# A change to a kernel

A Trainium2 kernel in raw Bass. Each change is traced through the code before it is run; then its result is given, and at the end why.

## The inputs

From the reference program:

~~~python
D_MODEL = 1024
BATCH = 1
SEQ = 512
DEPTH = 2
HEAD_DIM = 64
RET_HEADS = 8
DIL_HEADS = 8
SB_HEADS = D_MODEL // HEAD_DIM
RET_WIDTH = RET_HEADS * HEAD_DIM
DIL_WIDTH = DIL_HEADS * HEAD_DIM
SB_WIDTH = SB_HEADS * HEAD_DIM
HYB_IN = 4 * RET_WIDTH + 3 * DIL_WIDTH
D_FF = 2816
BLOCK = 128
RET_CHUNK = 128
RET_ROPE_THETA = 10000.0
ROPE_THETA = 500000.0
ROPE_DIM = HEAD_DIM // 4
DILATED_PATTERNS = ((128, 1), (512, 4), (2048, 16))
NORM_EPS = 1e-6
GN_EPS = 1e-5
N_EVEN = (DEPTH + 1) // 2
N_ODD = DEPTH // 2
MIX_WIDTH = D_MODEL
POOL_WIDTH = D_MODEL // 2
POOL_WINDOWS = (2, 4, 8, 16)
POOL_GROUPS = len(POOL_WINDOWS)
POOL_GC = POOL_WIDTH // POOL_GROUPS
NSA_HEADS = (MIX_WIDTH - POOL_WIDTH) // HEAD_DIM
KV_GROUPS = 2
HEADS_PER_GROUP = NSA_HEADS // KV_GROUPS
N_BRANCH = 3
CMP_LEN = 32
CMP_STRIDE = 16
SEL_LEN = 64
SEL_TOPN = 16
WINDOW = 512
Q_BLOCK = 128
D_FF_2 = 4 * D_MODEL
ROPE_THETA_2 = 10000.0
EPS = 1e-6
NEG = -1e30
FORCED_SCORE = 1e4
def setup_inputs(seed=0):
    out = dict(first_inputs(seed))
    for name, value in second_inputs(seed + 1).items():
        if name != "x":
            out[name + "_2"] = value
    return out
def setup_inputs(seed=0):
    import zlib
    import numpy as np
    out = dict(_drawn_inputs(seed))
    spreads = {}
    factors = {'ffn1_norm': 3.903,
     'ffn2_norm': 5.185,
     'ret_gn': 6.666,
     'final_norm': 2.67,
     'b_mod_2': 2.736,
     'norm1_2': 6.794,
     'q_norm_2': 8.0,
     'k_norm_2': 8.0}
    for name, (base, spread) in spreads.items():
        noise = np.random.default_rng([zlib.crc32(name.encode()), seed]).standard_normal(out[name].shape)
        drawn = base * np.exp(spread * noise) if base else spread * noise
        out[name] = __import__('jax').numpy.asarray(drawn.astype(out[name].dtype))
    for name, factor in factors.items():
        out[name] = (out[name] * factor).astype(out[name].dtype)
    return out
~~~

## The kernel

This version passes the check below. Parts that the changes do not touch are left out, as marked.

~~~python
import numpy as np
import concourse.bass as bass
from concourse import mybir
from contextlib import ExitStack
ALIGN = 64
F32, F32R = mybir.dt.float32, mybir.dt.float32r
ALU = mybir.AluOpType
ACT = mybir.ActivationFunctionType
AX = mybir.AxisListType
T = 512
KT = 8
RING = 4
AHEAD = 3
# ... lines 14 to 22 left out
    def up(self, key, by=1):
        self.count += by
        if not self.counted:
            assert key not in self.at, key
            self.at[key] = self.count
        assert self.at[key] == self.count
        return self.sem, by
# ... lines 30 to 34 left out
    def then_inc(self, sem, by):
        return self
# ... lines 37 to 39 left out
    def wait_ge(self, sem, value):
        if self.passed.get(sem, 0) < value:
            self.passed[sem] = value
            if self.eng is not None:
                self.eng.wait_ge(sem, value)
# ... lines 45 to 52 left out
    def activation(self, o, a, f, **kw):
        return self.eng.activation(o, a, f, **kw) if self.eng is not None else Blank()
    def tensor_tensor(self, o, a, b, f):
        return self.eng.tensor_tensor(o, a, b, f) if self.eng is not None else Blank()
    def scalar_tensor_tensor(self, o, a, s, b, f, g):
        return self.eng.scalar_tensor_tensor(o, a, s, b, f, g) if self.eng is not None else Blank()
    def tensor_scalar(self, o, a, s, t, f, g=None):
        if self.eng is None:
            return Blank()
        return self.eng.tensor_scalar(o, a, s, t, f) if g is None else self.eng.tensor_scalar(o, a, s, t, f, g)
# ... lines 63 to 82 left out
        self.src, self.pooled = [], set()
    def add(self, ap, size, pooled=False):
# ... lines 85 to 89 left out
    steps, folds = [], [(c, k) for c in range(6) for k in range(9)]
# ... lines 91 to 127 left out
    before = gate_up(0, None)
    before = gate_up(1, before)
    down(0, before)
    before = gate_up(2, None)
# ... lines 132 to 144 left out
    steps = []
# ... lines 146 to 202 left out
    steps += [("add", 1, 7), ("tile", 7)]
# ... lines 204 to 211 left out
    steps = []
# ... lines 213 to 220 left out
    def out(half, d, add=None):
# ... lines 222 to 257 left out
    steps += [("add", 1, 7), ("tile", 7)]
    return steps
def plan_nsa(stream, w, wo):
    at = [0]
    steps = []
# ... lines 263 to 265 left out
    def dense(*step):
        u = add_unit()
        steps.extend([step + (u,), ("load", u + AHEAD)])
# ... lines 269 to 282 left out
    dense("kv", 1)
    steps += [("pool", 0), ("u evac", 1), ("squeeze", 1)]
    dense("kv", 2)
    steps += [("narrow", 0), ("narrow", 1), ("u fine", 1)]
    dense("kv", 3)
    steps += [("pool", 1)]
    dense("pooled", 2)
    steps += [("u evac", 2), ("kc turn",), ("kv norm",)]
    dense("q", 0)
    steps += [("kv evac", t) for t in range(4)]
    dense("q", 1)
    steps += [("u fine", 2)]
# ... lines 295 to 334 stand in the diff
    steps = []
    def up(p, before):
        t0 = 0
        if p == 0:
            four = [stream.add(w1[t], 1024) for t in range(4)]
            steps.extend([("load", four[3]), ("mean",)] + [("scale", d) for d in range(KT)] + [("first", four)])
            for t in range(3):
                steps.extend([("load", four[3] + 1 + t), ("evac", 0, t)])
            t0, before = 4, (0, 3)
        for t in range(t0, 8):
            u = stream.add(w1[8 * p + t], 1024)
            steps.extend([("up", p, t, u), ("load", u + AHEAD)])
            if before:
                steps.append(("evac",) + before)
            before = (p, t)
        return before
# ... lines 351 to 365 left out
    before = up(0, None)
    before = up(1, before)
    down(0, before)
    before = up(2, None)
    down(1, before)
    before = up(3, None)
# ... lines 372 to 374 left out
def two_block_kernel(nc, ins, out):
    with ExitStack() as ctx:
# ... lines 377 to 392 left out
        ps = ctx.enter_context(nc.psum_tensor("ps", [128, 8, T], F32))
# ... lines 394 to 402 left out
        small = sb("small", [128, 18, 16])
# ... lines 404 to 420 left out
        tmp = sb("tmp", [128, slots, T], offset=slots_at)
# ... lines 422 to 424 left out
        def B(b):
            return ps[:, b, :]
        def S(i):
            return tmp[:, i, :]
# ... lines 429 to 439 left out
        steps = {
            F1_0: plan_ffn(stream, ins["f1i"][0], ins["f1o"][0]),
            HYB: plan_hyb(stream, ins["hyb"], ins["hybo"]),
            F2_0: plan_ffn(stream, ins["f2i"][0], ins["f2o"][0]),
            F1_1: plan_ffn(stream, ins["f1i"][1], ins["f1o"][1]),
            STICK: plan_stick(stream, ins["sb"], ins["sbo"]),
# ... lines 446 to 465 left out
        unit = signal("pe_unit")
# ... lines 467 to 469 left out
        h_hi, h_lo = signal("act_h_hi"), signal("dve_h_lo")
# ... lines 471 to 477 left out
        v_up, v_mid = signal("act_v"), signal("dve_v_mid")
# ... lines 479 to 484 left out
        turn, tee_a, tee_v, val = signal("pe_turn"), signal("act_tee"), signal("dve_tee"), signal("pe_val")
# ... lines 486 to 496 left out
        n_sq, n_var, n_rs, n_new, n_nrm, n_sn, n_rot = (signal("act_n_sq"), signal("dve_n_var"), signal("act_n_rs"),
# ... lines 498 to 504 left out
        squeeze, sig_ex, sil_up, narrow, vc_up, kc_t, kc_up = (
            signal("pe_squeeze"), signal("act_sig"), signal("dve_sil"), signal("pe_narrow"), signal("act_vc"),
            signal("pe_kc_turn"), signal("act_kc"))
        cmp_mm, cmp_low, cmp_ex, cmp_den, cmp_mask, cmp_p, cmp_turn, pc_up = (
# ... lines 509 to 516 left out
        Z = {HYB: [region(tmp[:, 42:46, :], S(46))] * 2,
             STICK: [region(tmp[:, 40:44, :], S(44))],
             NSA_0: [region(tmp[:, 38:42, :], S(42)), region(tmp[:, 43:47, :], S(47))]}
        Z[NSA_1] = Z[NSA_0]
# ... lines 521 to 524 left out
        DIL_BIAS, NSA_BIAS = S(47), S(35)
# ... lines 526 to 534 left out
        vsw = tmp[:, 22:24, :].rearrange("p a (b c) -> p (a b) c", b=2)
# ... lines 536 to 548 left out
        def heads(ap):
            return ap.rearrange("p (h d) -> p h d", d=64)
        def kv_tmp(t):
            return heads(tmp[:, 42 + t, 0:256]), heads(tmp[:, 42 + t, 256:512])
        def q_tmp(t):
            return heads(S((46, 47, 48, 49)[t])), heads(S(36 + t % 2))
# ... lines 555 to 574 left out
        unit_at, bank_of = {}, {}
# ... lines 576 to 625 left out
        STICK_BANKS = ((6, 7), (2, 3), (4, 5))
# ... lines 627 to 629 left out
        def small_at(what, n):
            if what == "q":
                return small[:, 3 + 2 * n:5 + 2 * n, :].rearrange("p a c -> p (a c)")
            return small[:, n, 0:16] if what == "kv" else small[:, 9 + n, 0:2]
        def pe_program(pe):
# ... lines 635 to 749 left out
            def hyb(s):
                for step in steps[s]:
# ... lines 752 to 766 left out
                    elif kind == "score":
# ... lines 768 to 771 left out
                        if i < 4:
                            for g, group in enumerate(GROUPS):
                                bs = ((6, 7), (4, 5), (2, 3))[g]
# ... lines 775 to 783 left out
                        else:
                            for g, js in enumerate(((0,), (1, 3), (2,))):
                                bs = ((2, 3), (4, 5), (2, 3))[g]
# ... lines 787 to 843 left out
            def stick(s):
                for step in steps[s]:
# ... lines 846 to 861 left out
                    elif kind == "ch":
# ... lines 863 to 868 left out
                        bs = STICK_BANKS[g]
# ... lines 870 to 935 left out
            def nsa(s):
                for step in steps[s]:
# ... lines 938 to 944 left out
                    elif kind in ("kv", "q"):
                        _, j, u = step
                        b0 = 0 if kind == "kv" else 4
# ... lines 948 to 954 stand in the diff
                        product(3, u, h_of(s), range(KT), True, True).then_inc(*unit.up(u))
                        free[3] = [(gate_row, s)]
                    elif kind == "turn kv":
# ... lines 958 to 960 left out
                        pe.wait_ge(*n_rot[s, "kv", t])
# ... lines 962 to 974 left out
                    elif kind == "turn q":
                        t = step[1]
                        b = 4 + t
                        pe.wait_ge(*n_rot[s, "q", t])
# ... lines 979 to 1052 left out
                    elif kind == "A":
# ... lines 1054 to 1057 left out
                        for g, group in enumerate(GROUPS):
                            bs = ((2, 3), (4, 5), (6, 7))[g]
# ... lines 1060 to 1150 left out
        def act_program(act):
# ... lines 1152 to 1215 left out
            def scale(s, d):
                l, half = (s - NSA_0) // 2, (s - NSA_0) % 2
                act.wait_ge(*mod_done[2 * l + half, 1])
                parts = HALVES if d == 0 else WHOLE
                for n, c in enumerate(parts):
                    act.wait_ge(*h_scaled[s, d, n])
                    i = act.activation(hh[:, d, c], S(scaled_slots(d)[0])[:, c], ACT.Identity,
                                       scale=mod[:, l, 3 * half + 1, d:d + 1], bias=mod[:, l, 3 * half, d:d + 1])
                    if n == len(parts) - 1:
                        i.then_inc(*h_hi.up((s, d)))
# ... lines 1226 to 1251 left out
            def hyb(s):
                for step in steps[s]:
# ... lines 1254 to 1258 left out
                    elif kind == "v evac":
# ... lines 1260 to 1262 left out
                        for t in range(4):
                            act.activation((vd, vr)[half][:, t, :], B(4 * half + t), ACT.Copy,
                                           scale=rstd_t[:, 2 * t:2 * t + 1]).then_inc(*v_up.up((s, half, t)))
# ... lines 1266 to 1281 left out
                    elif kind == "score" and step[1] < 4:
                        i = step[1]
                        act.table(EXP)
                        for group in GROUPS:
                            for t in group:
                                for hd in range(2):
                                    z = block_of(Z[s][0], hd, 3 - t)
                                    st = small[:, i % 2, 8 * hd:8 * hd + 8]
# ... lines 1290 to 1318 left out
            def stick(s):
                for step in steps[s]:
# ... lines 1321 to 1325 left out
                    elif kind == "v evac":
                        half = step[1]
                        act.wait_ge(*rstd_t_up[s])
                        act.wait_ge(*unit[unit_at[s, "v", half]])
                        for t in range(4):
                            act.activation(vs[:, t, half * T:(half + 1) * T], B(4 * half + t), ACT.Copy,
                                           scale=rstd_t[:, 2 * t:2 * t + 1]).then_inc(*v_up.up((s, half, t)))
# ... lines 1333 to 1335 left out
                    elif kind == "ch":
# ... lines 1337 to 1340 left out
                        for hd in range(2):
                            if g == 2 or i:
                                act.wait_ge(*s_take[(i, 0, hd) if g == 2 else (i - 1, 1, hd) if g else (i - 1, 2, hd)])
                            act.activation(tmp[:, 25 + 2 * (g % 2) + hd, 0:w], ps[:, STICK_BANKS[g][hd], 0:w], ACT.Sigmoid,
                                           scale=-1.0).then_inc(*s_stay.up((i, g, hd)))
                    elif kind == "turn":
# ... lines 1347 to 1349 left out
                        for n in (0, 2, 4):
                            act.wait_ge(*turn[s, i, n])
                            o = TEE[s][0][:, 512 * n:512 * n + 512] if n < 4 else TEE[s][1]
                            act.activation(o, B((2, 3, 4, 5, 1)[n]), ACT.Copy).then_inc(*tee_a.up((s, i, n)))
# ... lines 1354 to 1357 left out
            def nsa(s):
                for step in steps[s]:
                    kind = step[0]
                    if kind == "load":
                        weights(step[1])
                    elif kind == "mean":
                        norm_halves(s)
                    elif kind == "scale":
# ... lines 1366 to 1384 stand in the diff
                        act.wait_ge(*t_kv[s, t])
                        act.activation(kTh[:, :, t * 128:(t + 1) * 128], ps[:, b, 0:256].rearrange("p (n t) -> p n t", t=128),
                                       ACT.Copy).then_inc(*kt_hi.up((s, t)))
                    elif kind == "gate row":
                        act.wait_ge(*unit[unit_at[s, "gates"]])
                        act.wait_ge(*t_kv[s, 0])
                        act.activation(gate_row_s[0:32, :], ps[0:32, 3, :], ACT.Copy).then_inc(*gate_row.up(s))
                    elif kind == "gate turn":
                        act.wait_ge(*gate_t_mm[s])
                        act.activation(gate_s[:, :].rearrange("p (t c) -> p t c", c=24),
                                       ps[:, 1, 0:128].rearrange("p (t c) -> p t c", c=32)[:, :, 0:24], ACT.Exp,
                                       scale=-1.0).then_inc(*gate_ex.up(s))
                    elif kind == "copies":
                        kv = step[1]
                        b = 4 + kv
                        act.wait_ge(*unit[unit_at[s, "window", kv]])
                        if kv:
                            act.wait_ge(*win_add[s, 0, 1])
                        for g in range(2):
                            src = ps[64 * g:64 * g + 64, b, :]
                            act.activation(tmp[0:64, 43 + g, :], src, ACT.Copy)
                            act.activation(tmp[64:128, 43 + g, 0:511], src[:, 1:512], ACT.Copy).then_inc(*win_copy.up((s, kv, g)))
                    elif kind == "squeeze":
                        kv = step[1]
                        act.wait_ge(*squeeze[s, kv])
                        act.wait_ge(*h_lo[s, 7])
                        act.activation(tmp[ROWS[kv], SIL, 256:320], ps[ROWS[kv], 4 + kv, 0:64], ACT.Exp,
                                       scale=-1.0).then_inc(*sig_ex.up((s, kv)))
                    elif kind == "turn q":
                        t = step[1]
                        act.wait_ge(*t_q[s, t])
                        act.activation(qT[:, :, t * 128:(t + 1) * 128],
                                       B(4 + t).rearrange("p (n t) -> p n t", t=128),
                                       ACT.Copy).then_inc(*qt_up.up((s, t)))
                    elif kind == "split":
# ... lines 1420 to 1425 left out
                        act.activation(Sr(49), qT[:, i, :], ACT.Copy).then_inc(*qk_hi.up((s, i, 0)))
                    elif kind == "narrow":
                        kv = step[1]
                        act.wait_ge(*narrow[s, kv])
                        if kv:
                            act.activation(vcmp, ps[:, 5, 0:128], ACT.Copy).then_inc(*vc_up.up(s))
                        else:
                            act.wait_ge(*squeeze[s, 1])
                            act.activation(tmp[0:32, 29, 0:128], ps[0:32, 4, 0:128], ACT.Square).then_inc(*n_sq.up((s, "kc", 0)))
                            norm_root(s, "kc")
                    elif kind == "kc turn":
                        act.wait_ge(*kc_t[s])
                        act.wait_ge(*win_zero[s])
                        for g in range(2):
                            i = act.activation(kcT[ROWS[g], 32 * g:32 * g + 32], ps[ROWS[g], 5, 0:32], ACT.Copy)
                        i.then_inc(*kc_up.up(s))
                    elif kind == "u evac":
                        g = step[1]
                        act.wait_ge(*unit[unit_at[s, "pooled", g]])
                        if g:
                            act.wait_ge(*u_mm[s, g - 1])
                        act.activation(ssum[:, :], B(bank_of[unit_at[s, "pooled", g]]), ACT.Copy).then_inc(*u_up.up((s, g)))
                    elif kind == "pool":
                        g = step[1]
                        act.wait_ge(*u_mm[s, g])
# ... lines 1451 to 1457 stand in the diff
                        for g in range(2):
                            act.activation(S(36 + g), B(g), ACT.Copy).then_inc(*pc_up.up((s, g)))
                    elif kind == "A":
                        c = step[1]
                        for group in GROUPS:
                            for t in group:
                                for hd in range(2):
                                    z = block_of(Z[s][c % 2], hd, 3 - t)
                                    st = small[:, 16 + c % 2, 8 * hd:8 * hd + 8]
                                    act.wait_ge(*low[s, c, t, hd])
                                    act.activation(z, z, ACT.Exp, scale=-1.0, bias=st[:, t:t + 1],
                                                   accum_out=st[:, 4 + t:5 + t]).then_inc(*ex.up((s, c, t, hd)))
                    elif kind == "B":
# ... lines 1471 to 1475 left out
                        for n in (0, 2, 4):
                            act.wait_ge(*turn[s, c, n])
                            o = TEE[s][0][:, 512 * n:512 * n + 512] if n < 4 else TEE[s][1]
                            act.activation(o, B((2, 3, 4, 5, 6)[n]), ACT.Copy).then_inc(*tee_a.up((s, c, n)))
                    elif kind == "C" and step[1] % 2:
                        mix(s, 4 + step[1] // 2, 1, val[s, step[1]])
            def norm_root(s, what):
                rows = slice(0, 32) if what == "kc" else slice(0, 128)
                v, z = (small_at(what, n)[rows] for n in range(2))
                act.wait_ge(*n_var[s, what])
                act.activation(z, v, ACT.Ln).then_inc(*n_rs.up((s, what, 0)))
                act.wait_ge(*n_rs[s, what, 0])
                act.activation(z, z, ACT.Exp, scale=-0.5).then_inc(*n_rs.up((s, what, 1)))
# ... lines 1489 to 1526 left out
        def dve_program(dve):
# ... lines 1528 to 1551 left out
            def norm(s):
# ... lines 1553 to 1592 left out
            def ffn(s):
                for step in steps[s]:
# ... lines 1595 to 1605 left out
                    elif kind == "evac":
# ... lines 1607 to 1610 left out
                        for m, o in enumerate((i, j)):
                            u = unit_at[s, ("gate", "up")[m], p, t]
# ... lines 1613 to 1617 left out
                    elif kind == "add":
                        _, p, d = step
                        add(s, p, d, unit_at[s, "down", p, d], 0.5, p == 2)
# ... lines 1621 to 1634 stand in the diff
            def hyb(s):
                shuf_r = [(i + 16) % 32 for i in range(32)]
                shuf_d = [(i + 8) % 16 if i < 16 else i for i in range(32)]
                for step in steps[s]:
                    kind = step[0]
                    if kind == "load":
# ... lines 1641 to 1643 left out
                    elif kind == "norm":
                        norm(s)
                        norm_t(s)
                    elif kind == "v evac" and step[1] == 1:
                        for t in range(4):
                            v3, mu = heads(vr[:, t, :]), small[:, 2 + t, 0:8]
                            dve.wait_ge(*v_up[s, 1, t])
# ... lines 1651 to 1668 left out
                    elif kind == "split":
# ... lines 1670 to 1673 left out
                    elif kind == "score" and step[1] < 4:
                        i = step[1]
                        dve.wait_ge(*tab_in["bias"]["bias"])
# ... lines 1677 to 1683 stand in the diff
                        dve.wait_ge(*ex[s, i, 1, 1])
                        dve.reciprocal(dens, dens).then_inc(*den.up((s, i)))
                        dve.wait_ge(*den[s, i])
                        for hd in range(2):
                            for t in (3, 2, 1, 0):
                                z = block_of(Z[s][0], hd, 3 - t)
                                m = dve.tensor_scalar(z, z, small[:, i % 2, 8 * hd + 4 + t:8 * hd + 5 + t], None, ALU.mult)
# ... lines 1691 to 1693 left out
                    elif kind == "score":
# ... lines 1695 to 1701 left out
                        for g, js in enumerate(((0,), (1, 3), (2,))):
                            bs = ((2, 3), (4, 5), (2, 3))[g]
# ... lines 1704 to 1803 left out
            def scale(s, d):
                l, half = (s - NSA_0) // 2, (s - NSA_0) % 2
                i, j = scaled_slots(d)
                parts = HALVES if d == 0 else WHOLE
                for n, c in enumerate(parts):
                    dve.wait_ge(*root2[s, n if d == 0 else 1])
                    if s == NSA_0:
                        m = dve.scalar_tensor_tensor(S(i)[:, c], x[:, d, c], gains[:, 6, d:d + 1], rstd[:, c], ALU.mult, ALU.mult)
                    else:
                        m = dve.tensor_tensor(S(i)[:, c], x[:, d, c], rstd[:, c], ALU.mult)
                    m.then_inc(*h_scaled.up((s, d, n)))
                for n, c in enumerate(parts):
                    dve.wait_ge(*h_scaled[s, d, n])
                    dve.tensor_scalar(S(j)[:, c], S(i)[:, c], mod[:, l, 3 * half + 1, d:d + 1], mod[:, l, 3 * half, d:d + 1],
                                      ALU.mult, ALU.add).then_inc(*h_fine.up((s, d, n)))
                dve.wait_ge(*h_fine[s, d, len(parts) - 1])
                dve.wait_ge(*h_hi[s, d])
                dve.tensor_tensor(hl[:, d, :], S(j), f32(hh[:, d, :]), ALU.subtract).then_inc(*h_lo.up((s, d)))
            def root_means(s, what, n):
                rows = slice(0, 32) if what == "kc" else slice(0, 128)
                v, z, y = (small_at(what, m)[rows] for m in range(3))
                dve.wait_ge(*n_var[s, what, "sum"])
                dve.tensor_scalar(v, v, 1.0 / 64, 1e-6, ALU.mult, ALU.add).then_inc(*n_var.up((s, what)))
                dve.wait_ge(*n_rs[s, what, 1])
                dve.tensor_tensor(y, z, z, ALU.mult).then_inc(*n_new.up((s, what, 0)))
                dve.wait_ge(*n_new[s, what, 0])
                dve.scalar_tensor_tensor(y, y, -0.5, v, ALU.mult, ALU.mult).then_inc(*n_new.up((s, what, 1)))
                dve.wait_ge(*n_new[s, what, 1])
                dve.scalar_tensor_tensor(v, y, 1.5, z, ALU.add, ALU.mult).then_inc(*n_new.up((s, what, 2)))
# ... lines 1833 to 1835 left out
            def q_table(a, t, h):
                z = qtab[:, a, t, :] if h is None else qtab[:, a, t, 32 * h:32 * h + 32]
                return z.unsqueeze(1).to_broadcast([128, 8, z.shape[1]])
# ... lines 1839 to 1843 left out
            def nsa(s):
                l = (s - NSA_0) // 2
                for step in steps[s]:
                    kind = step[0]
                    if kind == "load":
# ... lines 1849 to 1851 left out
                    elif kind == "scale":
                        scale(s, step[1])
                    elif kind == "x scale" and s == NSA_0:
                        dve.wait_ge(*k_up[1, "exp"])
                        for d in range(KT):
                            dve.scalar_tensor_tensor(x[:, d, :], x[:, d, :], gains[:, 6, d:d + 1], ssum2[:, :], ALU.mult,
                                                     ALU.mult).then_inc(*h_scaled.up(("x", d)))
                    elif kind in ("kv norm", "q norm"):
# ... lines 1860 to 1871 stand in the diff
                        src = heads(ps[:, t, 0:256])
                        r = small_at("kv", 0)[:, 4 * t:4 * t + 4]
                        dve.wait_ge(*n_new[s, "kv", 2])
                        dve.tensor_tensor(n, src, r.unsqueeze(2).to_broadcast([128, 4, 64]), ALU.mult).then_inc(*n_nrm.up((s, "kv", t)))
                        dve.wait_ge(*n_nrm[s, "kv", t])
                        dve.wait_ge(*tabs_up[s, "k"])
                        for h in range(2):
                            m = dve.tensor_tensor(pairs(sn[:, :, 32 * h:32 * h + 32]), pairs(n[:, :, 32 - 32 * h:64 - 32 * h]),
                                                  kv_table(1, t, h), ALU.mult)
                        m.then_inc(*n_sn.up((s, "kv", t)))
# ... lines 1882 to 1903 stand in the diff
                        cols = slice(t * 128, (t + 1) * 128)
                        dve.wait_ge(*kt_hi[s, t])
                        dve.tensor_tensor(kTl[:, :, cols], ps[:, b, 0:256].rearrange("p (n t) -> p n t", t=128), f32(kTh[:, :, cols]),
                                          ALU.subtract).then_inc(*kt_lo.up((s, t)))
                    elif kind == "gate turn":
# ... lines 1909 to 1912 left out
                    elif kind == "copies":
# ... lines 1914 to 1917 left out
                        for g in range(2):
                            w_ = tmp[:, 43 + g, :].rearrange("p (n s) -> p n s", s=16)
                            dve.wait_ge(*win_copy[s, kv, g])
                            for hf in range(2):
                                src = w_[:, hf:hf + 31, :].rearrange("p n (j two) -> p j n two", two=2)[:, :, :, 0]
# ... lines 1923 to 1949 left out
                    elif kind == "narrow" and step[1] == 0:
                        t, sn = heads(tmp[0:32, 29, 0:128]), heads(tmp[0:32, 29, 128:256])
                        v = small_at("kc", 0)[0:32]
                        dve.wait_ge(*n_sq[s, "kc", 0])
                        dve.tensor_reduce(v, t, AX.X, ALU.add).then_inc(*n_var.up((s, "kc", "sum")))
                        root_means(s, "kc", 2)
                        dve.wait_ge(*n_new[s, "kc", 2])
                        dve.tensor_tensor(t, heads(ps[0:32, 4, 0:128]), v.unsqueeze(2).to_broadcast([32, 2, 64]),
                                          ALU.mult).then_inc(*n_nrm.up((s, "kc", 0)))
                        dve.wait_ge(*n_nrm[s, "kc", 0])
# ... lines 1960 to 1962 left out
                        m.then_inc(*n_sn.up((s, "kc", 0, 0)))
                        dve.wait_ge(*n_sn[s, "kc", 0, 0])
                        dve.tensor_tensor(t, t, c_table(0, None), ALU.mult).then_inc(*n_sn.up((s, "kc", 0)))
# ... lines 1966 to 1970 left out
                    elif kind == "u fine":
# ... lines 1972 to 1976 left out
                        dve.wait_ge(*u_pool[s, g, 0])
                        dve.tensor_tensor(cur[:, 0:16], cur[:, 0:16], ssum[:, 0:16], ALU.subtract)
                        dve.scalar_tensor_tensor(cur[:, 16:T], cur[:, 16:T], 0.5 ** (g + 1), ssum[:, 16:T], ALU.mult,
# ... lines 1980 to 2002 stand in the diff
                        dve.reciprocal(dn, dn).then_inc(*cmp_den.up((s, n, "rec")))
                        dve.wait_ge(*cmp_den[s, n, "rec"])
                        dve.wait_ge(*gate_fin[s, 1])
                        dve.tensor_tensor(dn.rearrange("p (t h) -> p t h", h=8), dn.rearrange("p (t h) -> p t h", h=8),
                                          gate_t[:, 2 * n:2 * n + 2, 0, :], ALU.mult).then_inc(*cmp_den.up((s, n, "gate")))
                        dve.wait_ge(*cmp_den[s, n, "gate"])
                        dve.wait_ge(*cmp_mask[s, n])
                        dve.tensor_tensor(p3, p3, dn.unsqueeze(2).to_broadcast([128, 16, 32]), ALU.mult).then_inc(*cmp_p.up((s, n)))
                    elif kind == "A":
                        c = step[1]
                        dve.wait_ge(*tab_in["causal"][s])
                        if c >= 2:
# ... lines 2015 to 2022 stand in the diff
                        dens = dens_of(16 + c % 2)
                        dve.wait_ge(*ex[s, c, 1, 1])
                        dve.reciprocal(dens, dens).then_inc(*den.up((s, c, 0)))
# ... lines 2026 to 2062 left out
            for d in range(KT):
                dve.wait_ge(*h_hi[F1_0, d])
                dve.scalar_tensor_tensor(hl[:, d, :], x[:, d, :], gains[:, 0, d:d + 1], f32(hh[:, d, :]), ALU.mult,
                                         ALU.subtract).then_inc(*h_lo.up((F1_0, d)))
# ... lines 2067 to 2078 left out
        def pool_program(pool):
# ... lines 2080 to 2173 left out
            def nsa(s):
# ... lines 2175 to 2188 left out
                for step in steps[s]:
                    kind = step[0]
                    if kind == "kv evac":
                        t = step[1]
                        n, sn = kv_tmp(t)
                        pool.wait_ge(*n_sn[s, "kv", t])
                        z = ktab[:, :, 0, t, :].unsqueeze(2).to_broadcast([128, 2, 2, 64])
                        n4 = n.rearrange("p (a h) d -> p a h d", a=2)
                        pool.tensor_tensor(n4, n4, z, ALU.mult).then_inc(*n_rot.up((s, "kv", t, 0)))
                        pool.wait_ge(*n_rot[s, "kv", t, 0])
                        pool.tensor_tensor(n, n, sn, ALU.add).then_inc(*n_rot.up((s, "kv", t)))
                    elif kind == "q evac":
                        t = step[1]
                        n, sn = q_tmp(t)
                        pool.wait_ge(*n_sn[s, "q", t])
                        pool.tensor_tensor(n, n, sn, ALU.add).then_inc(*n_rot.up((s, "q", t)))
                    elif kind == "narrow" and step[1] == 0:
                        t, sn = heads(tmp[0:32, 29, 0:128]), heads(tmp[0:32, 29, 128:256])
                        pool.wait_ge(*n_sn[s, "kc", 0])
                        pool.tensor_tensor(t, t, sn, ALU.add).then_inc(*n_rot.up((s, "kc", 0)))
                    elif kind == "u evac":
# ... lines 2210 to 2213 left out
                        if g == 1:
                            pool.wait_ge(*h_lo[s, KT - 1])
                        if g == 3:
                            pool.wait_ge(*t_kv[s, 3])
                        chain, end = pool_ends(g)
                        for n, (cur, to, sh) in enumerate(chain):
                            if n:
# ... lines 2221 to 2227 stand in the diff
                            p3 = S(36 + n)[:, 256 * t:256 * t + 256].rearrange("p (h n) -> p h n", n=32)
                            mc = cmpmask[:, 128 + 64 * n + 32 * t:160 + 64 * n + 32 * t].unsqueeze(1).to_broadcast([128, 8, 32])
                            m = pool.tensor_tensor(p3, p3, mc, ALU.mult)
                        m.then_inc(*cmp_mask.up((s, n)))
                    elif kind == "soft":
                        c = step[1]
                        pool.wait_ge(*den[s, c])
                        for hd in range(2):
                            for t in (3, 2, 1, 0):
                                z = block_of(Z[s][c % 2], hd, 3 - t)
                                m = pool.tensor_scalar(z, z, small[:, 16 + c % 2, 8 * hd + 4 + t:8 * hd + 5 + t], None, ALU.mult)
# ... lines 2239 to 2263 left out
        def sp_program(sp):
            def weights(u):
                if u >= units:
                    return
                src, n = stream.src[u]
# ... lines 2269 to 2386 left out
def pack(w):
    k, n = w.shape
    return np.ascontiguousarray(w.reshape(k // 128, 128, n // 128, 128).transpose(2, 1, 0, 3).reshape(n // 128, 128, k))
# ... lines 2390 to 2439 left out
def lay(inp):
# ... lines 2441 to 2456 left out
    for kind, p in HYB_UNITS:
# ... lines 2458 to 2466 left out
    a["sbo"] = pack(inp["sb_w_out"][0])
# ... lines 2468 to 2470 left out
    nsa, small = [], []
    for l in range(2):
        w = inp["w_in_2"][l]
        u, q, kv, g = w[:, :512], w[:, 512:1024].reshape(1024, 8, 64), w[:, 1024:1792], w[:, 1792:]
        q = q[:, hp].reshape(1024, 512)
        kc, ks, kw, vc, vs, vw = [kv[:, i * 128:(i + 1) * 128] for i in range(6)]
        g = g.reshape(1024, 8, 3).transpose(0, 2, 1).reshape(1024, 24)
# ... lines 2478 to 2484 stand in the diff
        small.append(np.concatenate([pe, w2, psc, a["_ctab"], np.tile(a["_inv_count"], (128, 1))], 1))
    a["nsa"], a["nsa_small"] = np.stack(nsa), np.stack(small)
    del a["_ctab"], a["_inv_count"]
# ... lines 2488 to 2492 left out
    a["mixo"] = np.stack([pack(w[rows]) for w in inp["w_out_2"]])
    a["ff1"] = np.stack([pack(w) for w in inp["w_ff1_2"]])
    a["ff2"] = np.stack([pack(w) for w in inp["w_ff2_2"]])
# ... lines 2496 to 2515 left out
~~~

## The check

Each version is built for the chip and then run in the instruction-level simulator with its race detector on. The run must end, and the outputs must be finite and agree with the reference within bounds. A version can fail by a data race, a semaphore race, a deadlock, NaN or inf, wrong values, a read of memory that it has not written, or a refusal by the build. The simulator fills memory that was never written with NaN and refuses most reads of bytes that still belong to an earlier tile.

## Change 1, to the kernel above

~~~diff
--- before.py
+++ after.py
@@ -295,40 +295,44 @@
     dense("q", 2)
     steps += [("pool", 2), ("turn kv", 0), ("turn kv", 1)]
     dense("q", 3)
-    steps += [("turn kv", 2), ("turn kv", 3)]
+    steps += [("turn kv", 2), ("turn kv", 3), ("q squares",)] + [("q evac", t) for t in range(4)]
+    dense("pooled", 3)
+    steps += [("u evac", 3), ("turn q", 0), ("turn q", 1), ("q norm",)]
     dense("gates")
-    steps += [("gate row",), ("q norm",), ("q evac", 0), ("q evac", 1)]
-    dense("pooled", 3)
-    steps += [("gate turn",), ("u evac", 3), ("q evac", 2), ("q evac", 3)]
-    steps += [("turn q", t) for t in range(4)] + [("split", 0), ("cmp", 0)]
+    steps += [("gate row",), ("turn q", 2), ("turn q", 3), ("gate turn",), ("split", 0), ("cmp", 0), ("u fine", 3),
+              ("pool", 3)]
     halves = [(d, 0, 4) for d in range(KT)]
     early = [(d, 4, 2) for d in range(KT)]
     for c in range(11):
         if 1 <= c <= 8:
             steps.append(("soft", c - 1))
         if c == 1:
-            steps += [("u fine", 3), ("pool", 3), ("cmp", 1)]
+            steps += [("cmp p", 0), ("cmp", 1)]
         if c >= 3:
             steps.append(("C", c - 3))
         if 2 <= c < 10:
             steps.append(("B", c - 2))
-        if c == 2:
-            steps.append(("pc",))
         outs([halves.pop(0) for _ in range((0, 2, 2, 1, 1, 1, 1, 0, 0, 0, 0)[c])])
         outs([early.pop(0) for _ in range((0, 0, 0, 0, 0, 0, 0, 2, 2, 2, 2)[c])])
+        if c == 2:
+            steps += [("cmp p", 1), ("pc",)]
         if c < 8:
             steps.append(("A", c))
             if c % 2 == 1 and c < 7:
                 steps.append(("split", c // 2 + 1))
+    late = []
     for d in range(KT):
         u = stream.add(wo[d, :, 6 * 128:8 * 128], 256)
         steps.append(("out", d, 6, 2, u))
         if d:
             steps.append(("add", d - 1, 6))
-        steps.append(("load", u + AHEAD))
+        if d + AHEAD < KT:
+            steps.append(("load", u + AHEAD))
+        else:
+            late.append(("load", u + AHEAD))
         if d:
             steps.append(("tile", d - 1))
-    steps += [("add", KT - 1, 6), ("tile", KT - 1)]
+    steps += [("add", KT - 1, 6), ("tile", KT - 1)] + late
     assert not halves and not early
     return steps
 def plan_rel(stream, w1, w2):
@@ -948,7 +952,10 @@
                         tokens(s, j, u, [b0 + t for t in range(4)])
                         if j == 3:
                             for t in range(4):
-                                free[b0 + t] = [(n_nrm, (s, kind, t))] + ([(v_up, (s, 0, t))] if kind == "kv" else [])
+                                if kind == "kv":
+                                    free[b0 + t] = [(n_nrm, (s, "kv", t)), (v_up, (s, 0, t))]
+                                else:
+                                    free[b0 + t] = [(n_sn, (s, "q", t)), (n_sq, (s, "q", t))]
                     elif kind == "gates":
                         u = step[1]
                         claim(3)
@@ -1366,19 +1373,20 @@
                         scale(s, step[1])
                     elif kind == "tile":
                         tile(s + 1, step[1])
-                    elif kind in ("kv norm", "q norm"):
-                        what = kind[:-5]
-                        act.wait_ge(*unit[unit_at[s, "v", int(what == "q")]])
+                    elif kind == "kv norm":
+                        act.wait_ge(*unit[unit_at[s, "v", 0]])
                         act.wait_ge(*win_add[s, 1, 1])
-                        n, b0, o = (256, 0, 0) if what == "kv" else (512, 4, 4)
                         for t in range(4):
-                            if what == "q" and t == 0:
-                                act.wait_ge(*h_lo[s, 7])
-                            dst = tmp[:, 42 + t, 0:n] if what == "kv" else S(46 + t)
-                            act.activation(dst, ps[:, b0 + t, 0:n], ACT.Square).then_inc(*n_sq.up((s, what, t)))
-                            if what == "kv":
-                                act.activation(vsw[:, t, :], ps[:, t, 256:512], ACT.Copy).then_inc(*v_up.up((s, 0, t)))
-                        norm_root(s, what)
+                            act.activation(tmp[:, 42 + t, 0:256], ps[:, t, 0:256], ACT.Square).then_inc(*n_sq.up((s, "kv", t)))
+                            act.activation(vsw[:, t, :], ps[:, t, 256:512], ACT.Copy).then_inc(*v_up.up((s, 0, t)))
+                        norm_root(s, "kv")
+                    elif kind == "q squares":
+                        act.wait_ge(*unit[unit_at[s, "v", 1]])
+                        act.wait_ge(*n_rot[s, "kv", 3])
+                        for t in range(4):
+                            act.activation(S(38 + t), B(4 + t), ACT.Square).then_inc(*n_sq.up((s, "q", t)))
+                    elif kind == "q norm":
+                        norm_root(s, "q")
                     elif kind == "turn kv":
                         t = step[1]
                         b = (1, 2)[t % 2]
@@ -1451,7 +1459,7 @@
                         act.activation(a0h[:, g, :], B(POOL_BANK[g]), ACT.Copy, scale=pscale[:, g:g + 1]).then_inc(*a_hi.up((s, 0, g)))
                     elif kind == "cmp":
                         n = step[1]
-                        act.wait_ge(*cmp_low[s, n, 1])
+                        act.wait_ge(*cmp_low[s, n, 2])
                         act.activation(S(36 + n), S(36 + n), ACT.Exp).then_inc(*cmp_ex.up((s, n)))
                     elif kind == "pc":
                         act.wait_ge(*cmp_turn[s])
@@ -1621,14 +1629,14 @@
             def mix_lo(s, slot, src):
                 dve.wait_ge(*a_hi[s, 0, slot])
                 dve.tensor_tensor(a0l[:, slot, :], src, f32(a0h[:, slot, :]), ALU.subtract).then_inc(*a_lo.up((s, 0, slot)))
-            def low_scores(s, i, g, z, st, bs, bias):
+            def low_scores(s, i, g, z, st, bs, bias, scale):
                 dve.wait_ge(*score[s, i, g])
                 for t in GROUPS[g]:
                     n = (t + 1) * 128
                     c = PSCOL[3 - t]
                     for hd in range(2):
                         dve.tensor_tensor_reduce(out=block_of(z, hd, 3 - t), in0=ps[:, bs[hd], c:c + n], in1=bias[:, T - n:T],
-                                                 scale=-0.125, scalar=1e30, op0=ALU.add, op1=ALU.min,
+                                                 scale=scale(t, hd), scalar=1e30, op0=ALU.add, op1=ALU.min,
                                                  accum_out=small[:, st, 8 * hd + t:8 * hd + t + 1]).then_inc(*low.up((s, i, t, hd)))
             def dens_of(st):
                 return small[:, st, :].rearrange("p (h c) -> p h c", c=8)[:, :, 4:8]
@@ -1677,7 +1685,8 @@
                         if i:
                             dve.wait_ge(*turn[s, i - 1, 4])
                         for g in range(3):
-                            low_scores(s, i, g, Z[s][0], i % 2, ((6, 7), (4, 5), (2, 3))[g], DIL_BIAS)
+                            low_scores(s, i, g, Z[s][0], i % 2, ((6, 7), (4, 5), (2, 3))[g], DIL_BIAS,
+                                       lambda t, hd: -0.125)
                     elif kind == "soft":
                         i = step[1]
                         dens = dens_of(i % 2)
@@ -1860,12 +1869,15 @@
                         what = kind[:-5]
                         v = small_at(what, 0)
                         for t in range(4):
-                            src = kv_tmp(t)[0] if what == "kv" else q_tmp(t)[0]
+                            src = kv_tmp(t)[0] if what == "kv" else heads(S(38 + t))
                             n = src.shape[1]
                             dve.wait_ge(*n_sq[s, what, t])
                             m = dve.tensor_reduce(v[:, n * t:n * t + n], src, AX.X, ALU.add)
                         m.then_inc(*n_var.up((s, what, "sum")))
                         root_means(s, what, 4 * n)
+                        if what == "q":
+                            dve.wait_ge(*n_new[s, "q", 2])
+                            dve.tensor_scalar(v, v, -0.125, None, ALU.mult).then_inc(*n_new.up((s, "q", 3)))
                     elif kind == "kv evac":
                         t = step[1]
                         n, sn = kv_tmp(t)
@@ -1882,22 +1894,18 @@
                     elif kind == "q evac":
                         t = step[1]
                         n, sn = q_tmp(t)
-                        r = small_at("q", 0)[:, 8 * t:8 * t + 8]
-                        dve.wait_ge(*n_new[s, "q", 2])
-                        dve.tensor_tensor(n, heads(B(4 + t)), r.unsqueeze(2).to_broadcast([128, 8, 64]),
-                                          ALU.mult).then_inc(*n_nrm.up((s, "q", t)))
-                        dve.wait_ge(*n_nrm[s, "q", t])
+                        q = heads(B(4 + t))
+                        dve.wait_ge(*unit[unit_at[s, "v", 1]])
+                        dve.wait_ge(*h_lo[s, KT - 1])
                         dve.wait_ge(*tabs_up[s, "q"])
                         if t >= 2:
                             dve.wait_ge(*n_rot[s, "q", t - 2])
                         else:
                             dve.wait_ge(*narrow[s, 1])
                         for h in range(2):
-                            m = dve.tensor_tensor(sn[:, :, 32 * h:32 * h + 32], n[:, :, 32 - 32 * h:64 - 32 * h], q_table(1, t, h),
-                                                  ALU.mult)
-                        m.then_inc(*n_sn.up((s, "q", t, 0)))
-                        dve.wait_ge(*n_sn[s, "q", t, 0])
-                        dve.tensor_tensor(n, n, q_table(0, t, None), ALU.mult).then_inc(*n_sn.up((s, "q", t)))
+                            dve.tensor_tensor(sn[:, :, 32 * h:32 * h + 32], q[:, :, 32 - 32 * h:64 - 32 * h], q_table(1, t, h),
+                                              ALU.mult)
+                        dve.tensor_tensor(n, q, q_table(0, t, None), ALU.mult).then_inc(*n_sn.up((s, "q", t)))
                     elif kind == "turn kv":
                         t = step[1]
                         b = (1, 2)[t % 2]
@@ -1980,23 +1988,32 @@
                                                  ALU.subtract).then_inc(*u_pool.up((s, g)))
                     elif kind == "cmp":
                         n = step[1]
-                        b = 1
-                        p = S(36 + n)
-                        p3 = p.rearrange("p (h n) -> p h n", n=32)
-                        mx, dn = small[:, 12 + n, :], small[:, 14 + n, :]
+                        p3 = S(36 + n).rearrange("p (h n) -> p h n", n=32)
+                        mx = small[:, 12 + n, :]
                         dve.wait_ge(*cmp_mm[s, n])
                         dve.wait_ge(*tab_in["mk"][s])
-                        dve.wait_ge(*narrow[s, 1])
+                        dve.wait_ge(*n_new[s, "q", 3])
+                        for t in range(2):
+                            r = small_at("q", 0)[:, 16 * n + 8 * t:16 * n + 8 * t + 8].rearrange("p (i g) -> p g i", g=2)
+                            m = dve.tensor_tensor(p3[:, 8 * t:8 * t + 8, :].rearrange("p (g i) n -> p g i n", g=2),
+                                                  ps[:, 1, 256 * t:256 * t + 256].rearrange("p (g i n) -> p g i n", g=2, i=4),
+                                                  r.unsqueeze(3).to_broadcast([128, 2, 4, 32]), ALU.mult)
+                        m.then_inc(*cmp_low.up((s, n, 0)))
+                        dve.wait_ge(*cmp_low[s, n, 0])
                         for t in range(2):
                             bc = cmpmask[:, 64 * n + 32 * t:64 * n + 32 * t + 32].unsqueeze(1).to_broadcast([128, 8, 32])
-                            m = dve.scalar_tensor_tensor(p3[:, 8 * t:8 * t + 8, :], B(b).rearrange("p (h n) -> p h n", n=32)[:, 8 * t:8 * t + 8, :],
-                                                         0.125, bc, ALU.mult, ALU.add)
-                        m.then_inc(*cmp_low.up((s, n, 0)))
-                        dve.wait_ge(*cmp_low[s, n, 0])
+                            m = dve.scalar_tensor_tensor(p3[:, 8 * t:8 * t + 8, :], p3[:, 8 * t:8 * t + 8, :], -1.0, bc, ALU.mult,
+                                                         ALU.add)
+                        m.then_inc(*cmp_low.up((s, n, 1)))
+                        dve.wait_ge(*cmp_low[s, n, 1])
                         dve.tensor_reduce(mx, p3, AX.X, ALU.max).then_inc(*cmp_den.up((s, n, "max")))
                         dve.wait_ge(*cmp_den[s, n, "max"])
                         dve.tensor_tensor(p3, p3, mx.unsqueeze(2).to_broadcast([128, 16, 32]), ALU.subtract).then_inc(
-                            *cmp_low.up((s, n, 1)))
+                            *cmp_low.up((s, n, 2)))
+                    elif kind == "cmp p":
+                        n = step[1]
+                        p3 = S(36 + n).rearrange("p (h n) -> p h n", n=32)
+                        dn = small[:, 14 + n, :]
                         dve.wait_ge(*cmp_ex[s, n])
                         dve.tensor_reduce(dn, p3, AX.X, ALU.add).then_inc(*cmp_den.up((s, n, "sum")))
                         dve.wait_ge(*cmp_den[s, n, "sum"])
@@ -2015,8 +2032,11 @@
                             dve.wait_ge(*turn[s, c - 2, 4])
                         else:
                             dve.wait_ge(*(gate_t_mm[s] if c == 0 else u_mm[s, 3]))
+                        dve.wait_ge(*n_new[s, "q", 3])
+                        r = small_at("q", 0)
                         for g in range(3):
-                            low_scores(s, c, g, Z[s][c % 2], 16 + c % 2, ((2, 3), (4, 5), (6, 7))[g], NSA_BIAS)
+                            low_scores(s, c, g, Z[s][c % 2], 16 + c % 2, ((2, 3), (4, 5), (6, 7))[g], NSA_BIAS,
+                                       lambda t, hd: r[:, 8 * t + 2 * (c // 2) + hd:8 * t + 2 * (c // 2) + hd + 1])
                     elif kind == "soft":
                         c = step[1]
                         i, br = c // 2, c % 2
@@ -2221,7 +2241,7 @@
                                 pool.wait_ge(*u_sum[s, g, n - 1])
                             pool.tensor_tensor(to[:, sh:T], cur[:, sh:T], cur[:, 0:T - sh], ALU.add)
                             pool.tensor_copy(to[:, 0:sh], cur[:, 0:sh]).then_inc(*u_sum.up((s, g, n) if n < g else (s, g)))
-                    elif kind == "cmp":
+                    elif kind == "cmp p":
                         n = step[1]
                         pool.wait_ge(*cmp_den[s, n, "sum"])
                         for t in range(2):
@@ -2478,7 +2498,7 @@
         g = np.concatenate([g, np.zeros((1024, 104), np.float32)], 1)
         kc, vc, u = pack(kc), pack(vc), pack(u)
         nsa.append(np.concatenate([kc, vc, u[:2], pack_tokens(np.concatenate([ks, kw, vs, vw], 1)), u[2:3], pack_tokens(q),
-                                   pack(g), u[3:]]))
+                                   u[3:], pack(g)]))
         pe = inp["cmp_pe_2"][l].reshape(2, 16, 128).transpose(2, 0, 1).reshape(128, 32)
         w2 = inp["cmp_w2_2"][l].reshape(128, 64)
         psc = inp["pool_scale_2"][l].reshape(4, 128).T
~~~

### Trace

1. Hunks in order.
- `plan_nsa`: `q squares` and four `q evac` now come before `pooled 3`. `q norm` follows `turn q 0/1`, and `gates` comes after. `u fine 3`/`pool 3` move ahead of `A 0`. `cmp` is split into `cmp` and `cmp p`, and the last three loads go into `late`.
- PE: `free[4+t]` for q becomes `n_sn` plus `n_sq`.
- ACT: squares of banks 4..7 go to S(38..41), and the root is a separate step. `cmp` Exp waits on `cmp_low` 2.
- DVE: `low_scores` takes a scale callable, and the hyb caller passes -0.125. `q norm` sums S(38+t) and adds `n_new` "q",3. `q evac` reads PSUM banks 4..7 unnormalised. `cmp` multiplies by the row factor. `A` passes a per-partition scale.
- Pool: the mask moves to `cmp p`. Packing: `u[3:]` before `pack(g)`.

2. Does the weight order match? The plan adds kc, vc and the pooled and kv units, then q 0..3, pooled 3 and gates. The packing ends `pack_tokens(q), u[3:], pack(g)`. The two agree.

3. Are the late loads safe? For d = 0..4, d + 3 < 8 holds, so the load is issued in place. For d = 5, 6, 7 it goes to `late`. `out 7` needs the load issued at d = 4. The deferred units belong to the next stage, whose steps follow. Closed.

4. Is the arithmetic the same? Rotation is linear in the row factor, so it may follow the rotation. v is multiplied by -0.125 in place after `n_new` 2. `A` computes (score + bias) × (-0.125 r); before, the factor was -0.125, on scores that already held r. The column is `8 * t + 2 * (c // 2) + hd`; c = 0, t = 0, hd = 0 gives 0, and c = 7, t = 3, hd = 1 gives 31, inside the 32 columns of small rows 3 and 4. In qT, slice n holds heads 2n and 2n+1, which matches.
For `cmp`, r is viewed as `(i g) -> g i`, so score column g·4+i takes position 2i+g. Then -1.0 × p3 + bc restores 0.125 × score + mask. Values close.

5. Do rows 3 and 4 of `small` survive until A 7? kv uses rows 0..2, kc 9..11, mx 12..13, dn 14..15 and st 16..17. ACT writes z in rows 5 and 6. Nothing printed overwrites 3 and 4 within the stage. Both uses wait on `n_new[s, "q", 3]`. Closed.

6. Operands: `cmp`'s first multiply has one PSUM input and an SBUF factor with three free dims (g, i, n), a rank that `n4` in the Pool code also has. `tensor_tensor_reduce` now gets a [128,1] slice as `scale`; the Vector engine reads such scalars, but the wrapper for that builder is left out, so the form remains a small build risk.

7. Slots 38..41: who reads the squares, and who writes next? DVE sums them after `n_sq`. ACT's `q norm` waits `n_var`, which follows those sums, and `gate row` comes after on ACT. `A 0` writes Z there on DVE itself, after `q norm`. `pool_ends` is left out, so chain 3's slots are not settled.

8. Slots 36 and 37: Pool's adds for t = 2, 3 read sn there, and `cmp 0` writes S(36). PE waits `n_rot[s,"q",2]` and `n_rot[s,"q",3]` in the turns before issuing `cmp 0`, and DVE waits `cmp_mm[s,0]`. Ordered. `q evac` 2 and 3 wait `n_rot` t-2. Closed.

9. A cycle? DVE q evac 0..3 needs only the q unit, `h_lo` (DVE's own, earlier), tables, `narrow` and Pool's adds. Pool does q evac 0..3 in order. PE runs pooled 3, then turns 0 and 1. ACT runs squares, u evac 3, turns 0 and 1, then the root, which needs DVE's sums. DVE reaches `q norm` without waiting on ACT's turns of q. `cmp p` 0 waits `cmp_ex`, which ACT issues at `cmp 0`. `cmp p` 1 precedes `pc`. No cycle appears.

10. Banks 4..7: formerly, what ordered ACT's square of B(4+t) against DVE's read? Square, then `n_sq`, the sum, `n_new` 2, and only then the DVE multiply. That chain is gone. The ACT lines now are
`act.wait_ge(*n_rot[s, "kv", 3])`
`act.activation(S(38 + t), B(4 + t), ACT.Square)`.
The DVE lines are `q = heads(B(4 + t))`, with waits on the q unit, `h_lo`, `tabs_up` and `narrow` or `n_rot` t-2. None of these is signalled by a square.
Trip t = 0: ACT finishes `turn kv 3` and signals `kt_hi[s,3]`. It then starts reading bank 4. DVE waits for that same `kt_hi`, does one 256-column subtract, and starts three reads of bank 4. ACT's 512-column read is of similar length to DVE's subtract, so overlap is likely near bank 4. Later trips drift but remain unordered.
The Trainium skill's PSUM page says ScalarE-read with VectorE-read on one bank and quadrant also raises a collision, with wrong data returned. So this is an unordered PSUM bank conflict.

11. Does the PE rewrite of bank 4+t stay behind ACT's read? `turn q` sets b = 4 + t and waits `n_rot[s,"q",t]`, which comes from Pool after DVE's `n_sn`. It no longer implies `n_sq`. The new `free` list names `n_sq`, but it acts only where a claim of b is made. No claim stands between `b = 4 + t` and the wait; the lines after 978 are left out. If a claim is there, the write is ordered; if not, this is a second, read-against-write race on the same banks. The printed lines do not decide it.

12. Bank 1 for `cmp 1`: DVE's last PSUM read signals `cmp_low` 0, the key it had before the change, so a release through it still covers both reads. That release is not shown.

13. Weighing: values, slots, packing and step order hold. The lost order between ACT squares and DVE rotation on banks 4..7 is the first fault met, with a possible PE write race behind it. Whether the check objects to two readers is the main doubt, along with the unseen claim. The forecast is a race on banks 4..7.

Verdict before the run: it fails with a data race (chance of passing: 45 in 100).

### Result

The version failed with a data race.

~~~text
PsumBankConflict: PSUM bank conflict (core 0): DVE READ(ps) and the earlier Activation READ(ps) both use PSUM bank 4, partitions 0-31, and nothing orders them: the earlier instruction is Activation instruction #929 and engine DVE is only synchronized with Activation instructions through #928.
Prior Instruction I-25340 : ACT Activation wait:S[pool_n_rot]>=9 out=[dt.float32@s_tmp_77_set+19456:[[25600, 128], [1, 512]]] in=[dt.float32@ps_set+2048:[[4096, 128], [1, 512]], 0, 1, 0] func=ActivationFunctionType.Square  update:S[act_n_sq]++1
Current Instruction I-21514 : DVE TensorTensor wait:S[pe_narrow]>=2 out=[dt.float32@s_tmp_77_set+18432:[[25600, 128], [64, 8], [1, 32]]] in=[dt.float32@ps_set+2080:[[4096, 128], [64, 8], [1, 32]], dt.float32@s_tmp_77_set+15616:[[25600, 128], [0, 8], [1, 32]]] op=AluOpType.mult 
~~~

## Trying a fix

Step 10 found this: Activation #929 is the square of bank 4 into S(38) (offset 19456), and the DVE multiply is `q evac` 0 into S(36) (18432), synchronized only through #928. Each `q evac` needs its own square's signal, `n_sq[s, "q", t]`, on banks 4 to 7.

~~~diff
--- before.py
+++ after.py
@@ -1896,4 +1896,5 @@
                         n, sn = q_tmp(t)
                         q = heads(B(4 + t))
+                        dve.wait_ge(*n_sq[s, "q", t])
                         dve.wait_ge(*unit[unit_at[s, "v", 1]])
                         dve.wait_ge(*h_lo[s, KT - 1])
~~~

The wait puts every DVE read of bank 4 + t after that bank's square. It also closes step 11: the turn waits for Pool's `n_rot`, which follows `n_sn` and so the square. ACT issues all four squares without waiting for `q evac`, so no cycle arises and no count changes. Left over are the unseen slots of chain 3 beside S(38) to S(41) and the per-partition `scale` of `tensor_tensor_reduce`. Chance of passing: 77 in 100.

The patched version passed the check.

The run confirms the cause: one wait ends the conflict, and the check raises no other fault; the patched version was not run on a chip. The wait cures it and keeps the early `q evac` on raw queries. Given up is only a read by DVE beside or before the square of the same bank. The unit wait below it is now redundant, since the square waits on the same unit. No printed line shows another place to mend.

## Why change 1 failed

Two reads of one PSUM bank and quadrant by ScalarE and VectorE need an order, as a read and a write do. The rule is the one that step 10 takes from the Trainium skill's PSUM page, and the check applies it too. Before the change the order came as a by-product: DVE's multiply waited on `n_new[s, "q", 2]`, which follows the sum of the squares. On a chip, two such reads that overlap raise a collision error and can return wrong data (not run).

The trace in hindsight. The forecast of a race on banks 4..7 was right, and step 10 decided it: none of DVE's waits came from a square. Its overlap in time is an estimate; the check needs only a missing order.

Step 11 left a PE write after ACT's read open because the claim lines are left out. In the patched version that doubt closes without them, since the `turn q` wait on `n_rot` now follows the square. Steps 6, 7 and 12 leaned on unseen lines (the wrapper, `pool_ends`, bank 1's release); the passing run settles those for the check only.

To carry over. When a change takes away a wait in front of a PSUM access, list the accesses of the other engines to the same bank and quadrant, reads included, and find the chain of waits that orders each pair; two readers also collide.
